# Attention-branch gate projection moved out of the Strassen stream and into attention as filler work, with pools, slots and banks rebalanced

A Trainium2 kernel in Tile, reviewed for correctness before it was run.

## The reference

~~~python
import jax, jax.numpy as jnp
from jax import lax
import numpy as np
D_MODEL = 1024
BATCH = 1
SEQ = 1024
DEPTH = 2
N_HEADS = D_MODEL // 128
QK_NOPE_DIM = 64
QK_ROPE_DIM = 32
QK_HEAD_DIM = QK_NOPE_DIM + QK_ROPE_DIM
V_HEAD_DIM = 64
ATTN_WIDTH = N_HEADS * V_HEAD_DIM
Q_LORA_RANK = D_MODEL // 4
KV_LORA_RANK = D_MODEL // 4
ROPE_THETA = 10000.0
Q_BLOCK = 128
FOURIER_WIDTH = D_MODEL // 2
FOURIER_GROUP_DIM = 128
N_FOURIER_GROUPS = FOURIER_WIDTH // FOURIER_GROUP_DIM
N_BRANCHES = 2
NORM_EPS = 1e-6
IN_WIDTH = (Q_LORA_RANK + KV_LORA_RANK + QK_ROPE_DIM + ATTN_WIDTH
            + 2 * FOURIER_WIDTH + N_BRANCHES * D_MODEL)
kernel_name = "hybrid_mla_fourier_gated_encoder"
def _rms_norm(x, g):
    xf = x.astype(jnp.float32)
    y = xf * lax.rsqrt(jnp.mean(xf * xf, axis=-1, keepdims=True) + NORM_EPS)
    return (y * g.astype(jnp.float32)).astype(x.dtype)
def _rope_tables(seq_len, dtype):
    half = QK_ROPE_DIM // 2
    inv_freq = ROPE_THETA ** (-jnp.arange(half, dtype=jnp.float32) / half)
    pos = jnp.arange(seq_len, dtype=jnp.float32)
    ang = pos[:, None] * inv_freq[None, :]
    return jnp.cos(ang).astype(dtype), jnp.sin(ang).astype(dtype)
def _apply_rope(x, cos, sin):
    half = QK_ROPE_DIM // 2
    x1, x2 = x[..., :half], x[..., half:]
    c, s = cos[:, None, :], sin[:, None, :]
    return jnp.concatenate([x1 * c - x2 * s, x2 * c + x1 * s], axis=-1)
def _split_in(p):
    sizes = [Q_LORA_RANK, KV_LORA_RANK, QK_ROPE_DIM, ATTN_WIDTH,
             FOURIER_WIDTH, FOURIER_WIDTH, D_MODEL]
    idx = []
    acc = 0
    for s in sizes:
        acc += s
        idx.append(acc)
    return jnp.split(p, idx, axis=-1)
def _bidirectional_attention(q, k, v):
    b, h, s, dk = q.shape
    nb = s // Q_BLOCK
    scale = QK_HEAD_DIM ** -0.5
    qb = q.reshape(b, h, nb, Q_BLOCK, dk).transpose(2, 0, 1, 3, 4)
    def one_block(q_blk):
        sc = jnp.einsum('bhqd,bhkd->bhqk', q_blk, k).astype(jnp.float32) * scale
        p = jax.nn.softmax(sc, axis=-1)
        return jnp.einsum('bhqk,bhkd->bhqd', p.astype(v.dtype), v)
    o = lax.map(one_block, qb)
    return o.transpose(1, 2, 0, 3, 4).reshape(b, h, s, V_HEAD_DIM)
def _mla_branch(c_q, c_kv, k_pe, q_latent_g, kv_latent_g, w_uq, w_ukv,
                q_head_g, k_head_g, cos, sin):
    b, s, _ = c_q.shape
    q = (_rms_norm(c_q, q_latent_g) @ w_uq).reshape(b, s, N_HEADS, QK_HEAD_DIM)
    kv = (_rms_norm(c_kv, kv_latent_g) @ w_ukv).reshape(b, s, N_HEADS, QK_NOPE_DIM + V_HEAD_DIM)
    k_nope, v = kv[..., :QK_NOPE_DIM], kv[..., QK_NOPE_DIM:]
    k_pe_h = jnp.broadcast_to(k_pe[:, :, None, :], (b, s, N_HEADS, QK_ROPE_DIM))
    k = jnp.concatenate([k_nope, k_pe_h], axis=-1)
    q = _rms_norm(q, q_head_g)
    k = _rms_norm(k, k_head_g)
    q = jnp.concatenate([q[..., :QK_NOPE_DIM], _apply_rope(q[..., QK_NOPE_DIM:], cos, sin)], axis=-1)
    k = jnp.concatenate([k[..., :QK_NOPE_DIM], _apply_rope(k[..., QK_NOPE_DIM:], cos, sin)], axis=-1)
    o = _bidirectional_attention(q.transpose(0, 2, 1, 3), k.transpose(0, 2, 1, 3),
                                 v.transpose(0, 2, 1, 3))
    return o.transpose(0, 2, 1, 3).reshape(b, s, ATTN_WIDTH)
def _fourier_branch(u):
    b, s, _ = u.shape
    ug = u.astype(jnp.float32).reshape(b, s, N_FOURIER_GROUPS, FOURIER_GROUP_DIM)
    f = jnp.real(jnp.fft.fft2(ug, axes=(1, 3), norm='ortho'))
    return f.reshape(b, s, FOURIER_WIDTH).astype(u.dtype)
def setup_inputs(seed: int = 0) -> dict:
    key = jax.random.key(seed)
    ks = jax.random.split(key, 14)
    L, D = DEPTH, D_MODEL
    def nrm(k, shape, fan_in):
        return jax.random.normal(k, shape, jnp.float32) * fan_in ** -0.5
    def gain(k, shape):
        return 1.0 + 0.05 * jax.random.normal(k, shape, jnp.float32)
    return {
        "x": jax.random.normal(ks[0], (BATCH, SEQ, D), jnp.float32),
        "norm_g": gain(ks[1], (L, D)),
        "w_in": nrm(ks[2], (L, D, IN_WIDTH), D),
        "q_latent_g": gain(ks[3], (L, Q_LORA_RANK)),
        "kv_latent_g": gain(ks[4], (L, KV_LORA_RANK)),
        "w_uq": nrm(ks[5], (L, Q_LORA_RANK, N_HEADS * QK_HEAD_DIM), Q_LORA_RANK),
        "w_ukv": nrm(ks[6], (L, KV_LORA_RANK, N_HEADS * (QK_NOPE_DIM + V_HEAD_DIM)), KV_LORA_RANK),
        "q_head_g": gain(ks[7], (L, QK_HEAD_DIM)),
        "k_head_g": gain(ks[8], (L, QK_HEAD_DIM)),
        "w_attn_proj": nrm(ks[9], (L, ATTN_WIDTH, D), ATTN_WIDTH),
        "w_fourier_proj": nrm(ks[10], (L, FOURIER_WIDTH, D), FOURIER_WIDTH),
        "b_merge": 0.1 * jax.random.normal(ks[11], (L, N_BRANCHES, D), jnp.float32),
        "w_out": nrm(ks[12], (L, D, D), D) * (2 * DEPTH) ** -0.5,
    }
def reference(x, norm_g, w_in, q_latent_g, kv_latent_g, w_uq, w_ukv, q_head_g,
              k_head_g, w_attn_proj, w_fourier_proj, b_merge, w_out):
    _, s, _ = x.shape
    cos, sin = _rope_tables(s, x.dtype)
    for l in range(DEPTH):
        h = _rms_norm(x, norm_g[l])
        p = h @ w_in[l]
        c_q, c_kv, k_pe, z_a, u_f, z_f, g_a, g_f = _split_in(p)
        o_a = _mla_branch(c_q, c_kv, k_pe, q_latent_g[l], kv_latent_g[l], w_uq[l], w_ukv[l],
                          q_head_g[l], k_head_g[l], cos, sin)
        y_a = (o_a * jax.nn.silu(z_a)) @ w_attn_proj[l]
        y_f = (_fourier_branch(u_f) * jax.nn.silu(z_f)) @ w_fourier_proj[l]
        m = (jax.nn.sigmoid(g_a + b_merge[l, 0]) * y_a
             + jax.nn.sigmoid(g_f + b_merge[l, 1]) * y_f)
        x = x + m @ w_out[l]
    return x
_drawn_inputs = setup_inputs
def setup_inputs(seed=0):
    import zlib
    import numpy as np
    out = dict(_drawn_inputs(seed))
    spreads = {}
    factors = {'norm_g': 4.523,
     'q_latent_g': 8.0,
     'kv_latent_g': 8.0,
     'w_uq': 3.629,
     'w_ukv': 3.277,
     'q_head_g': 8.0,
     'k_head_g': 8.0,
     'w_attn_proj': 3.274,
     'b_merge': 8.0}
    for name, (base, spread) in spreads.items():
        noise = np.random.default_rng([zlib.crc32(name.encode()), seed]).standard_normal(out[name].shape)
        drawn = base * np.exp(spread * noise) if base else spread * noise
        out[name] = __import__('jax').numpy.asarray(drawn.astype(out[name].dtype))
    for name, factor in factors.items():
        out[name] = (out[name] * factor).astype(out[name].dtype)
    return out
~~~

## The kernel before

This version passed the check below.

Parts that the change does not touch are left out, as marked.

~~~python
from contextlib import ExitStack
import numpy as np
import concourse.bacc as bacc
import concourse.bass as bass
import concourse.tile as tile
from concourse import mybir
from concourse.bass_utils import run_bass_kernel_spmd
from concourse.masks import make_identity
F32 = mybir.dt.float32
F32R = mybir.dt.float32r
AF = mybir.ActivationFunctionType
ALU = mybir.AluOpType
AX = mybir.AxisListType
L, D, S, P = 2, 1024, 1024, 128
H, NOPE, ROPE, DK, DV = 8, 64, 32, 96, 64
KD = D // P
ST = S // P
NG = 4
EPS = 1e-6
CW = 544
KV = 2 * DV + ROPE
POOL_K = (0, 2, 4)
D1, D2 = 2, 4
B_ST = 3
F_PRE = (1, 1)
F_C = (0, 1, 0, 0, 0, 1, 0, 0)
F_LAT = (2, 2)
F_Q = (0, 1, 0, 1, 0, 1, 0, 1)
F_KV = (0, 0, 0, 1, 0, 1, 0, 0)
AHEAD, BEHIND = 3, 2
B11, T2, B21, T3, T1, T4, B22 = range(7)
B_P, B_E, B_PT, B_KT, B_PF, B_S = (8, 8), 6, 4, 2, 2, 5
ORD = "SVV"
SEQ = ('u z0 T F0 z1 C0 G0 F1 z2 C1 F2 G1 C2 F3 z3 M C3 G2 G3', 'u z0 T F0 z1 C0 G0 F1 z2 C1 F2 G1 C2 F3 z3 G2 M C3 G3')
U0, ZF0, GA0, GF0 = 4, 8, 12, 20
def f(ap):
    return ap.bitcast(F32)
class Trunk:
    def __init__(self, ctx, tc, io):
        self.tc, self.nc, self.io = tc, tc.nc, io
        nc = self.nc
        self.ps_ctx = None
        pool = lambda name, bufs, **k: ctx.enter_context(tc.tile_pool(name=name, bufs=bufs, **k))
        self.const = pool("const", 1, side="left")
        self.wp = pool("wp", 1, side="left")
        self.io_p = pool("stage", B_ST, side="left")
        self.psum("p0")
        self.dram = pool("spill", 1, space=bass.MemoryType.DRAM)
        d = lambda name, shape: self.dram.tile(shape, F32, name=name)
# ... lines 50 to 60 left out
        self.rb = c.tile([P, S], F32, name="rb")
        make_identity(nc, self.rb[:, 0:P])
        self.identr = c.tile([P, P], F32R, name="identr")
        nc.vector.tensor_copy(self.identr, self.rb[:, 0:P])
        self.ident = f(self.identr)
        self.ones = c.tile([P, 1], F32, name="ones")
        nc.vector.memset(self.ones, 1.0)
        warm = c.tile([P, 1], F32, name="warm")
        nc.scalar.activation(warm, self.ones, AF.Square)
        self.mhalf = c.tile([P, 64], F32, name="mhalf")
        nc.gpsimd.memset(self.mhalf, -0.5)
        self.ng = c.tile([P, L, KD], F32, name="ng")
        nc.sync.dma_start(self.ng, io["norm_g"].rearrange("l p k -> p l k"))
        self.r = c.tile([P, ST], F32, name="r")
    def constants(self):
        nc, io, c = self.nc, self.io, self.const
        self.qlg = c.tile([P, L, 2], F32, name="qlg")
        nc.sync.dma_start(self.qlg, io["q_latent_g"].rearrange("l p k -> p l k"))
        self.kvlg = c.tile([P, L, 2], F32, name="kvlg")
        nc.sync.dma_start(self.kvlg, io["kv_latent_g"].rearrange("l p k -> p l k"))
        self.bm = c.tile([P, L, 2, KD], F32, name="bm")
        nc.sync.dma_start(self.bm, io["b_merge"].rearrange("l p b k -> p l b k"))
        self.hg = c.tile([P, L, 2], F32, name="hg")
# ... lines 84 to 86 left out
        self.rg = c.tile([P, L, 2, ROPE], F32, name="rg")
# ... lines 88 to 90 left out
        self.cs = c.tile([P, 2, ST, 16], F32, name="cs")
        nc.sync.dma_start(self.cs, io["rope"].rearrange("j p t d -> p j t d"))
    def psum(self, name, tr=1, fl=3):
# ... lines 94 to 97 left out
        self.ps = self.ps_ctx.enter_context(self.tc.tile_pool(name=name, bufs=2, space=bass.MemoryType.PSUM))
    def mm_ps(self, name):
        return self.ps.tile([P, 1024], F32, tag="mm", name=name)
    def tr_ps(self, name):
        return self.ps.tile([P, 512], F32, tag="tr", bufs=self.tr_n, name=name)
    def pv_ps(self, name):
        if not self.attn:
            return self.fl_ps(name)
        return self.ps.tile([P, 512], F32, tag="pv", bufs=1, name=name)
    def fl_ps(self, name):
        return self.ps.tile([P, 512], F32, tag="fl", bufs=self.fl_n, name=name)
    def stage(self, src, name):
        t = self.io_p.tile([P, S], F32, tag="st", name=name)
        if src is not None:
            self.nc.sync.dma_start(t, src)
        return t
    def split_pool(self, src, hi, lo):
# ... lines 115 to 119 left out
        nc.scalar.activation(hi, src, AF.Copy)
        nc.vector.tensor_tensor(lo, src, f(hi), op=ALU.subtract)
    def raw(self, src, n, name):
        t = self.wp.tile([P, 1024], F32, tag="raw", bufs=3, name=name)
        self.nc.sync.dma_start(t[:, :n], src)
        return t
    def op_tiles(self, name):
        return [self.wp.tile([P, 512], F32R, tag=t, bufs=4, name=f"{name}_{t}") for t in ("hi", "lo")]
    def wtile(self, src, n, name, width=P):
        raw = self.raw(src, n * width, f"{name}_r")
        out = []
        for j in range(0, n * width, 512):
            hi, lo = self.op_tiles(f"{name}{j}")
            self.split_pool(raw[:, j:j + 512], hi, lo)
            out += [(hi[:, k:k + width], lo[:, k:k + width]) for k in range(0, 512, width)]
        return out
    def wmat(self, pool, src, shape, step, name):
        nc = self.nc
        hi = pool.tile(shape, F32R, name=f"{name}_h")
        lo = pool.tile(shape, F32R, name=f"{name}_l")
        for k in range(0, shape[1], step):
            raw = self.wp.tile([P, 1024], F32, tag="raw", bufs=3, name=f"{name}_r{k}")
            r = raw[:, :step * shape[2]].rearrange("p (k m) -> p k m", k=step)
            nc.sync.dma_start(r, src[:, k:k + step, :])
            nc.scalar.activation(hi[:, k:k + step, :], r, AF.Copy)
            nc.vector.tensor_tensor(lo[:, k:k + step, :], r, f(hi[:, k:k + step, :]), op=ALU.subtract)
        return hi, lo
    def mm3(self, out, pairs):
        n = len(pairs)
        for i, (ah, al, bh, bl) in enumerate(pairs):
            self.nc.tensor.matmul(out, ah, bh, start=(i == 0), stop=False)
            self.nc.tensor.matmul(out, ah, bl, start=False, stop=False)
            self.nc.tensor.matmul(out, al, bh, start=False, stop=(i == n - 1))
    def fmc(self, ps, w, rhs, K, c):
        cs = slice(c * 512, c * 512 + 512)
        self.mm3(ps, [(*w[k], rhs[0][:, k, cs], rhs[1][:, k, cs]) for k in range(K)])
    def fm(self, w, rhs, K, name):
        ps = self.mm_ps(name)
# ... lines 158 to 160 left out
    def fm_part(self, ps, w, rhs, ks, K):
        for c in range(2):
            cs = slice(c * 512, c * 512 + 512)
            for k in ks:
# ... lines 165 to 167 left out
                self.nc.tensor.matmul(ps[:, cs], wh, rhs[1][:, k, cs], start=False, stop=(k == K - 1))
    def evac(self, ps, hi, lo, scale=None):
        nc = self.nc
        if scale is None:
# ... lines 172 to 176 left out
    def rstd(self, out, ss, n):
# ... lines 178 to 182 left out
        nc.gpsimd.tensor_tensor(out, ss, self.mhalf[:, :w], op=ALU.pow)
    def fill(self, n=1):
        for _ in range(n):
            if self.filler is not None:
                next(self.filler, None)
    def feed(self, l, t, xt, pool, xg):
# ... lines 189 to 192 left out
        if t == 0:
            self.acc = pool.tile([P, S], F32, tag="acc", bufs=1, name="acc")
            nc.scalar.activation(self.acc, xt, AF.Square)
        else:
            sq = pool.tile([P, S], F32, tag="sq", bufs=1, name=f"sq{t}")
            nc.scalar.activation(sq, xt, AF.Square)
            nc.vector.tensor_tensor(self.acc, self.acc, sq, op=ALU.add)
    def norm(self, pool):
# ... lines 201 to 204 left out
        ss = pool.tile([P, ST], F32, tag="ss", bufs=1, name="ss")
# ... lines 206 to 215 left out
    def tables(self, pool):
        nc = self.nc
        w = {"chan": 256, "pe": 516, "po": 512, "qo": 512, "qe": 512}
        t = pool.tile([P, 2, sum(w.values())], F32R, name="tables")
        nc.gpsimd.dma_start(t, self.io["tables"])
        alt = pool.tile([1, 1, 258], F32R, name="t_alt")
# ... lines 222 to 226 left out
        return out
    def u_products(self, l, i, xg, feed=None):
        nc = self.nc
        if i == 0:
# ... lines 231 to 255 left out
    def folded_u(self, l, xg, fp, fold):
        nc = self.nc
        mult, add, sub = ALU.mult, ALU.add, ALU.subtract
        for i in range(2):
# ... lines 260 to 262 left out
            t = lambda j, n: fp.tile([P, 512], F32, tag=f"h{j}", name=f"{n}{i}")
            r = [self.r[:, 2 * j + i:2 * j + i + 1] for j in range(4)]
            V = nc.vector
# ... lines 266 to 272 left out
            y = fp.tile([P, 4, 512], F32, tag="fy", name=f"fy{i}")
# ... lines 274 to 291 left out
    def fourier(self, g, fold, T, pool, mid):
        nc = self.nc
        add, sub = ALU.add, ALU.subtract
        V = nc.vector
        fh, fl = [self.part(fold, g, j) for j in range(2)]
        def pos(out, kind, tab, extra=False):
            tb = tab.rearrange("p j (k n) -> p j k n", k=2)
            if extra:
# ... lines 300 to 306 left out
        A = [pool.tile([P, 2, 2, P], F32R, tag=f"h{j}", name=f"A{j}_{g}") for j in range(2)]
        B = [pool.tile([P, 2, 2, P], F32R, tag=f"h{j + 2}", name=f"B{j}_{g}") for j in range(2)]
# ... lines 309 to 322 left out
    def channels(self, g, AB, T, pool, mid):
        nc = self.nc
        add, sub = ALU.add, ALU.subtract
        V = nc.vector
        A, B = AB
# ... lines 328 to 334 left out
        qs = pool.tile([P, 512], F32, tag="qs", name=f"qs{g}")
# ... lines 336 to 338 left out
        F = pool.tile([P, S], F32, tag="F", bufs=2, name=f"F{g}")
# ... lines 340 to 342 left out
    def gate(self, g, F, z, mid, gF):
        nc = self.nc
        V = nc.vector
# ... lines 346 to 350 left out
    def middle(self, m_ps, pool, mid, gF):
        nc = self.nc
        V = nc.vector
        G = pool.tile([P, NG, 2], F32, tag="G", name="G")
# ... lines 355 to 361 left out
    def phase_a(self, l, xg, fp, gF):
        nc, io = self.nc, self.io
        mult = ALU.mult
        T = None
        fold = [self.slot(f"fold{g}") for g in range(NG)]
        mid = [fp.tile([P, NG], F32R, name=f"mid{j}") for j in range(2)]
        mid += [fp.tile([P, NG], F32, name="mid2"), fp.tile([P, NG, 2], F32, name="mid3")]
        def make_z(g):
            ps = self.fm(self.wtile(io["w_fm"][l, ZF0 + g], KD, f"wz{g}"), xg, KD, f"zf{g}")
            z = fp.tile([P, S], F32, tag="z", bufs=2, name=f"zs{g}")
# ... lines 372 to 378 left out
        for step in SEQ[l].split():
# ... lines 380 to 384 left out
            elif kind == "T":
                T = self.tables(fp)
# ... lines 387 to 398 left out
        self.middle(m_ps, fp, mid, gF)
    def gate_a(self, l, t, xg, bank):
        nc, io = self.nc, self.io
        w = self.wtile(io["w_fm"][l, t], KD, f"waa{l}{t}")
        s = self.stage(None, f"saa{l}{t}")
        for c in range(2):
            cs = slice(c * 512, c * 512 + 512)
            ps = bank(f"aa{l}{t}{c}")
            self.fmc(ps, w, xg, KD, c)
            nc.vector.tensor_tensor(s[:, cs], ps, self.rb[:, cs], op=ALU.mult)
            if c == 1:
                e = self.stage(None, f"e{l}{t}")
                nc.scalar.activation(e, s, AF.Sigmoid)
                nc.gpsimd.tensor_tensor(s, s, e, op=ALU.mult)
                nc.sync.dma_start(self.za_d[t], s)
            yield
    def fill_b(self, l, xg, gF):
        nc, io = self.nc, self.io
        yield from self.gate_a(l, 0, xg, self.fl_ps)
        for t in range(KD):
            w = self.wtile(io["w_fp"][l, t], NG, f"wyf{l}{t}")
            s = self.stage(None, f"syf{l}{t}")
            for c in range(2):
                cs = slice(c * 512, c * 512 + 512)
                ps = self.fl_ps(f"yf{l}{t}{c}")
                self.mm3(ps, [(*w[k], gF[k][:, 0, cs], gF[k][:, 1, cs]) for k in range(NG)])
                nc.scalar.activation(s[:, cs], ps, AF.Copy)
                if c:
                    nc.sync.dma_start(self.mf_d[t], s)
                yield
        yield from self.gate_a(l, 1, xg, self.fl_ps)
    def mix(self, l, k, y0, y1):
        nc = self.nc
        sub = ALU.subtract
# ... lines 433 to 438 left out
        nc.gpsimd.tensor_tensor(b21, b21, b22, op=sub)
        for i, t in ((T2, b22), (T3, b12), (T1, b11), (T4, b21)):
            self.split_fast(t, self.X[i][0][:, k], self.X[i][1][:, k])
    def gates(self, l, xg, x_ctx, res_d):
        tc, nc = self.tc, self.nc
        xs, os = self.xs, self.os
        self.psum(f"pc{l}", 2)
        self.hd_ctx = ExitStack()
        self.hp = self.hd_ctx.enter_context(tc.tile_pool(name=f"hd{l}", bufs=1, side=os))
        self.load_head(0)
        t1 = self.hd_ctx.enter_context(tc.tile_pool(name=f"T14{l}", bufs=1, side=os))
        half = lambda k0, c: [x[:, k0:k0 + 4, c * 512:c * 512 + 512] for x in xg]
        self.X = {B11: half(0, 0), B21: half(4, 0), B22: half(4, 1)}
        mk = lambda p, i: [p.tile([P, 4, 512], F32R, name=f"X{i}{j}_{l}") for j in range(2)]
        self.X |= {i: mk(t1, i) for i in (T1, T4)}
        t_ctx = ExitStack()
        t2 = t_ctx.enter_context(tc.tile_pool(name=f"T23{l}", bufs=1, side=os))
        self.X |= {i: mk(t2, i) for i in (T2, T3)}
        early = []
        def turn():
            t_ctx.close()
            self.ep = self.hd_ctx.enter_context(tc.tile_pool(name=f"early{l}", bufs=2, side=os))
            st = {}
            early.append(st)
            early.append(self.prep(l, 0, 0, st))
            early.append(self.prep(l, 0, 1, st))
        with tc.tile_pool(name=f"ct{l}", bufs=1, side=xs) as cp:
            jobs = [("gf", GF0 + 2 * i) for i in range(4)] + [("ga", GA0 + 2 * i) for i in range(4)]
            stream = self.stream(l, jobs, cp, turn)
            next(stream)
            std = (x for t in (2, 3) for x in self.gate_a(l, t, xg, self.tr_ps))
            for k in range(4):
                y = [cp.tile([P, S], F32, tag="ct", bufs=4, name=f"y{l}{k}{j}") for j in range(2)]
                for j in range(2):
                    nc.sync.dma_start(y[j], res_d[k + 4 * j])
                self.mix(l, k, *y)
                next(std)
            for _ in std:
                pass
            for _ in stream:
                pass
        x_ctx.close()
        return early
    def stream(self, l, jobs, cp, turn):
        nc, io = self.nc, self.io
        add, sub = ALU.add, ALU.subtract
        J = len(jobs)
        steps = [(0, 0), (0, 2), (1, 0), (1, 2)]
        steps += [(j, i) for j in range(J) for i in ((1, 3, 4, 5, 6) if j < 2 else range(7))]
        loads = [s for s in steps if s[1] < 2]
        last = {(j, r): max(steps.index((j, i)) for i in ((0, 1, 2) if r == 0 else (1, 5))) for j in range(J) for r in range(2)}
        R, ops, sums, banks, tiles, due = {}, {}, {}, {}, {}, []
        bank = lambda tag, name: self.ps.tile([P, 512], F32, tag=tag, bufs=2, name=name)
        def pump(n):
            while len(R) < len(loads) and (len(R) < 3 or last[loads[len(R) - 3]] < n):
                j, i = loads[len(R)]
                R[j, i] = self.raw(io["w_fm"][l, jobs[j][1] + i], S, f"wf{l}{j}{i}")
        def prep(n):
            if n >= len(steps):
                return
            pump(n)
            j, i = steps[n]
            half = lambda r, h: R[j, r][:, h * 512:h * 512 + 512]
            if i == 1:
                s1, s2, s3, s4 = sums[j] = [cp.tile([P, 512], F32, tag=f"s{m}", name=f"S{m}_{l}{j}") for m in range(1, 5)]
# ... lines 504 to 507 left out
            if i in (0, 2, 5):
                src = half(i == 5, i != 0)
            else:
                src = sums[j][(None, 1, None, 2, 0, None, 3)[i]]
            ops[n] = self.op_tiles(f"A{l}{j}{i}")
            self.split_fast(src, *ops[n])
            pump(n + 1)
        def finish(j, m, t):
            kind, t0 = jobs[j]
            g = kind == "gf"
            n = t0 + m - (GF0 if g else GA0)
            nc.scalar.activation(t, t, AF.Sigmoid, bias=self.bm[:, l, int(g), n:n + 1])
            nc.sync.dma_start((self.gf_d if g else self.ga_d)[n], t)
        for n in range(AHEAD):
            prep(n)
        yield
        V = nc.vector
        lo, hi = slice(0, 512), slice(512, 1024)
        for n, (j, i) in enumerate(steps):
            prep(n + AHEAD)
            tag = ("b1", "bx", "b1", "bx", "bz", "bx", "bz")[i]
            fresh = i in (0, 1, 4)
# ... lines 530 to 534 left out
            for k in range(4):
                ks = slice(k * P, k * P + P)
                nc.tensor.matmul(b, ah[:, ks], bh[:, k, :], start=(fresh and k == 0), stop=False, skip_group_check=True)
                nc.tensor.matmul(b, ah[:, ks], bl[:, k, :], start=False, stop=False, skip_group_check=True)
                nc.tensor.matmul(b, al[:, ks], bh[:, k, :], start=False, stop=(k == 3), skip_group_check=True)
            if i == 0 or (i == 2 and j < 2):
                m = int(i == 0)
                tiles[j, m] = cp.tile([P, S], F32, tag="ct", bufs=4, name=f"c{l}{j}{m}")
# ... lines 543 to 545 left out
            elif i == 1:
                if j >= 2:
                    a = tiles[j, 0] = cp.tile([P, S], F32, tag="ct", bufs=4, name=f"c{l}{j}0")
                V.tensor_tensor(a[:, hi], b, t[:, lo], op=add)
            elif i == 2:
                V.tensor_tensor(a[:, lo], b, self.rb[:, lo], op=ALU.mult)
            elif i == 3:
                V.tensor_tensor(t[:, hi], b, t[:, lo], op=add)
            elif i == 4:
                V.tensor_tensor(t[:, hi], b, t[:, hi], op=add)
            elif i == 5:
                V.tensor_tensor(t[:, lo], b, t[:, lo], op=add)
            else:
                V.tensor_tensor(a[:, hi], b, a[:, hi], op=add)
            if i > 3:
                x, cs = (a, hi) if i == 6 else (t, lo if i == 5 else hi)
                due.append((n + BEHIND - 1, lambda x=x, cs=cs: nc.gpsimd.tensor_tensor(x[:, cs], x[:, cs], self.rb[:, cs], op=ALU.mult)))
                if i > 4:
                    due.append((n + BEHIND, lambda j=j, m=int(i == 5), x=x: finish(j, m, x)))
            while due and due[0][0] <= n:
                due.pop(0)[1]()
            if (j, i) == (J - 1, 3):
                turn()
            yield
        for _, do in due:
            do()
    def load_c(self, l, half):
        a, n = ((0, 256), (256, 288))[half]
        ctx = ExitStack()
        pool = ctx.enter_context(self.tc.tile_pool(name=f"wc{l}{half}", bufs=1, side=self.os))
        self.w_c = self.wmat(pool, self.io["w_c"][l][:, :, a:a + n], [P, KD, n], 2, f"wc{half}")
        return ctx
    def latent(self, l, half, xg, w_pool, lat, cp, cb):
        tc, nc, io = self.tc, self.nc, self.io
        n = (256, 288)[half]
        ss = cp.tile([P, ST], F32, name=f"ssc{half}")
        rr = cp.tile([P, ST], F32, name=f"rrc{half}")
        wh, wl = self.w_c
        for t in range(ST):
            ts = slice(t * P, (t + 1) * P)
            ps = self.mm_ps(f"c{half}{t}")[:, :n]
            for k in range(KD):
# ... lines 588 to 591 left out
            sq = cp.tile([P, 256], F32, tag="sqc", bufs=2, name=f"sqc{half}{t}")
# ... lines 593 to 619 left out
    def queries(self, l, lat, up):
# ... lines 621 to 623 left out
        for t in range(ST):
# ... lines 625 to 631 left out
            Q = up.tile([P, 2, 4, DK], F32, tag="Q", bufs=2, name=f"Q{t}")
            sq = up.tile([P, 2, 4, DK], F32, tag="sq", bufs=1, name=f"sqq{t}")
# ... lines 634 to 636 left out
            tmp = up.tile([P, 2, 4, ROPE], F32, tag="tmp", bufs=2, name=f"tq{t}")
# ... lines 638 to 641 left out
            ss = up.tile([P, 2, H], F32, tag="ssq", bufs=2, name=f"ssq{t}")
# ... lines 643 to 648 left out
    def keys(self, l, lat, up, kpe, ssk):
# ... lines 650 to 652 left out
        for t in range(ST):
# ... lines 654 to 660 left out
            R = up.tile([P, H, KV], F32, tag="KV", bufs=2, name=f"KV{t}")
            nc.scalar.activation(R[:, :, 0:128], pv, AF.Copy)
            kn = R[:, :, DV:DV + NOPE]
            sq = up.tile([P, H, NOPE], F32, tag="sq", bufs=1, name=f"sqk{t}")
            nc.scalar.activation(sq, pv[:, :, DV:128], AF.Square)
            ss = up.tile([P, 2, H], F32, tag="ssk", bufs=2, name=f"ssk{t}")
            nc.vector.tensor_reduce(ss[:, 0], sq, axis=AX.X, op=add)
            nc.vector.tensor_scalar(ss[:, 0], ss[:, 0], ssk[:, t:t + 1], None, op0=add)
            self.rstd(ss[:, 1], ss[:, 0], DK)
            rk = ss[:, 1].unsqueeze(2)
            nc.vector.tensor_tensor(kn, kn, rk.broadcast_to([P, H, NOPE]), op=mult)
            nc.gpsimd.tensor_tensor(R[:, :, 128:KV], kpe[:, t, :].unsqueeze(1).broadcast_to([P, H, ROPE]), rk.broadcast_to([P, H, ROPE]), op=mult)
            nc.sync.dma_start(self.kv_d[:, t], R)
            self.fill(F_KV[t])
    def layer(self, l, xg, x_ctx, res_d, out_d):
        tc, nc, io = self.tc, self.nc, self.io
        sub, mult, add = ALU.subtract, ALU.mult, ALU.add
        self.xs, self.os = (("right", "left"), ("left", "right"))[l % 2]
        xs, os = self.xs, self.os
        g_ctx = ExitStack()
        gp = g_ctx.enter_context(tc.tile_pool(name=f"g{l}", bufs=1, side=os))
        self.slot = lambda name: gp.tile([P, 2, S], F32R, tag="slot", bufs=NG, name=f"{name}_{l}")
        gF = []
        with tc.tile_pool(name=f"fo{l}", bufs=1, side=os) as fp:
            self.phase_a(l, xg, fp, gF)
        self.filler = self.fill_b(l, xg, gF)
        with tc.tile_pool(name=f"b{l}", bufs=1, side=xs) as bp:
            rt = self.rt = bp.tile([P, 4, ST, ROPE], F32, name="rt")
            self.rope_tables(l)
            kpe = bp.tile([P, ST, ROPE], F32, name="kpe")
            ssk = bp.tile([P, ST], F32, name="ssk")
            for half in range(2):
                if half == 0:
                    self.fill(F_PRE[0])
                    wcp = self.load_c(l, 0)
                else:
                    self.fill(F_PRE[1])
                with tc.tile_pool(name=f"lat{l}{half}", bufs=1, side=xs) as lp:
                    lat = [lp.tile([P, 2, S], F32R, name=f"lat{half}{j}") for j in range(2)]
                    with tc.tile_pool(name=f"c{l}{half}", bufs=1, side=xs) as cp:
                        cb = cp.tile([P, ST, 288], F32, name=f"cb{half}")
                        self.latent(l, half, xg, wcp, lat, cp, cb)
                        if half == 0:
                            wcp = self.load_c(l, 1)
                        if half:
                            kp = cb[:, :, 256:288]
                            tmp = cp.tile([P, ST, ROPE], F32, name="ktmp")
# ... lines 708 to 713 left out
                    with tc.tile_pool(name=f"u{l}{half}", bufs=1, side=xs) as up:
                        if half == 0:
                            self.queries(l, lat, up)
                        else:
                            self.keys(l, lat, up, kpe, ssk)
        for _ in self.filler:
            pass
        g_ctx.close()
        self.filler = None
        early = self.gates(l, xg, x_ctx, res_d)
        s_ctx = ExitStack()
        sp = s_ctx.enter_context(tc.tile_pool(name=f"s{l}", bufs=1, side=xs))
        sum_e = sp.tile([P, H, ST, 2], F32, name="sum_e")
        ap = s_ctx.enter_context(tc.tile_pool(name=f"at{l}", bufs=2, side=xs))
        self.psum(f"pa{l}", 2, 2)
        og = self.attention(l, ap, sum_e, early)
        s_ctx.close()
        self.hd_ctx.close()
        return og
    def load_head(self, h):
        nc, ap = self.nc, self.hp
        Qh = ap.tile([P, ST, DK], F32R, tag="Qh", bufs=1, name=f"Qh{h}")
        nc.sync.dma_start(f(Qh), self.q_d[:, :, h, :])
        KVh = ap.tile([P, ST, KV], F32R, tag="KVh", bufs=1, name=f"KVh{h}")
        nc.sync.dma_start(f(KVh), self.kv_d[:, :, h, :])
        self.loaded = Qh, KVh
    def prep(self, l, h, c, st):
        nc, ap = self.nc, self.ep
        if c == 0:
            Qh, KVh = self.loaded
            V = ap.tile([P, ST, 2 * DV], F32R, tag="V", name=f"V{h}")
            self.split_pool(f(KVh)[:, :, 0:DV], V[:, :, 0:DV], V[:, :, DV:2 * DV])
            kT = [ap.tile([DK, S], F32R, tag=f"kT{j}", bufs=B_KT, name=f"kT{j}_{h}") for j in range(2)]
            for cc in range(2):
                cs = slice(cc * 512, cc * 512 + 512)
                tp = self.tr_ps(f"kt{h}{cc}")
                for j in range(4):
                    nc.tensor.transpose(tp[:DK, j * P:(j + 1) * P].bitcast(F32R), KVh[:, cc * 4 + j, DV:KV], self.identr)
                self.evac(tp[:DK], kT[0][:, cs], kT[1][:, cs], self.hg[:DK, l, 1:2])
            st[h] = Qh, kT, V
        qT = [ap.tile([DK, 512], F32R, tag=f"qT{j}", name=f"qT{j}_{h}{c}") for j in range(2)]
        if c == 1 and h + 1 < H:
            self.load_head(h + 1)
        tp = self.tr_ps(f"qt{h}{c}")
        for j in range(4):
            nc.tensor.transpose(tp[:DK, j * P:(j + 1) * P].bitcast(F32R), st[h][0][:, c * 4 + j, :], self.identr)
        self.evac(tp[:DK], qT[0], qT[1], self.hg[:DK, l, 0:1])
        return {"h": h, "c": c, "qT": qT, "kT": st[h][1], "V": st[h][2], "P": []}
    def scores(self, u, j, ap, sum_e):
        nc = self.nc
        h, c, qT, kT = u["h"], u["c"], u["qT"], u["kT"]
        t = c * 4 + j
        js = slice(j * P, (j + 1) * P)
        halves = []
        nm2 = ap.tile([P, 2], F32, tag="nm2", bufs=4, name=f"nm2{h}{t}")
        for kc in range(2):
            ks = slice(kc * 512, kc * 512 + 512)
            s_ps = self.ps.tile([P, 512], F32, tag="s", bufs=B_S, name=f"s{h}{t}{kc}")
            self.mm3(s_ps, [(qT[0][:, js], qT[1][:, js], kT[0][:, ks], kT[1][:, ks])])
            nc.vector.tensor_reduce(nm2[:, kc:kc + 1], s_ps, axis=AX.X, op=ALU.max)
            halves.append(s_ps)
        nm = ap.tile([P, 1], F32, tag="nm", bufs=4, name=f"nm{h}{t}")
        nc.vector.tensor_reduce(nm, nm2, axis=AX.X, op=ALU.max, negate=True)
        moved = []
        for kc in range(2):
            e = ap.tile([P, 512], F32, tag="E", bufs=B_E, name=f"E{h}{t}{kc}")
            nc.scalar.activation(e, halves[kc], AF.Exp, bias=nm, accum_out=sum_e[:, h, t, kc:kc + 1])
            pt = ap.tile([P, 512], F32R, tag=f"P{kc}", bufs=B_P[kc], name=f"P{h}{t}{kc}")
# ... lines 782 to 784 left out
    def values(self, u, k, ap):
# ... lines 786 to 789 left out
        if k < ST:
# ... lines 791 to 793 left out
            pT = [ap.tile([P, 512], F32R, tag=f"pT{j}", bufs=B_PT, name=f"pT{j}_{h}{c}{k}") for j in range(2)]
        last = k == ST
        for kk, q, at in [x for x in u["due"] if last or x[2] <= k]:
            nc.tensor.matmul(u["o"], u["V"][:, kk, :], q[0], start=(u["n"] == 0), stop=False)
            u["n"] += 1
            nc.tensor.matmul(u["o"], u["V"][:, kk, :], q[1], start=False, stop=(u["n"] == ST))
        u["due"] = [x for x in u["due"] if not (last or x[2] <= k)]
        if k < ST:
            if k in POOL_K:
                pf = ap.tile([P, 512], F32, tag="pf", bufs=B_PF, name=f"pf{h}{c}{k}")
                nc.scalar.activation(pf, tp, AF.Copy)
                self.split_pool(pf, pT[0], pT[1])
                u["due"].append((k, pT, k + D2))
            else:
                self.evac(tp, pT[0], pT[1])
                u["due"].append((k, pT, k + D1))
    def attention(self, l, ap, sum_e, early):
        nc = self.nc
        units = [(h, c) for h in range(H) for c in range(2)]
        st, cur, second = early
        for j in range(4):
            self.scores(cur, j, ap, sum_e)
        oU = None
        for i, (h, c) in enumerate(units):
            nxt = None
            if i + 1 < len(units):
                nxt = second if i == 0 else self.prep(l, *units[i + 1], st)
            for j in range(4):
                k = 2 * j
                for what in ORD:
                    if what == "S" and nxt:
                        self.scores(nxt, j, ap, sum_e)
                    elif what == "V":
                        self.values(cur, k, ap)
                        k += 1
            self.values(cur, ST, ap)
            cs = slice(c * 512, c * 512 + 512)
            hh, hp = h % 2, h // 2
            if hh == 0 and c == 0:
                oU = ap.tile([P, S], F32, tag="oU", bufs=1, name=f"oU{hp}")
            o_ps = cur["o"]
            mine = slice(hh * DV, (hh + 1) * DV)
            rest = slice((1 - hh) * DV, (2 - hh) * DV)
            nc.scalar.activation(oU[mine, cs], o_ps[rest, :], AF.Copy)
            nc.vector.tensor_tensor(oU[mine, cs], o_ps[mine, :], oU[mine, cs], op=ALU.add)
            if hh and c:
                rinv = ap.tile([P, 2, ST], F32, tag="rinv", name=f"rinv{hp}")
                sv = sum_e[:, 2 * hp:2 * hp + 2]
                nc.vector.tensor_tensor(rinv, sv[:, :, :, 0], sv[:, :, :, 1], op=ALU.add)
                nc.vector.reciprocal(rinv, rinv)
                za = self.stage(self.za_d[hp], f"za{hp}")
                R = self.stage(None, f"R{hp}").rearrange("p (t j d) -> p t j d", t=ST, j=2)
                nc.gpsimd.tensor_scalar(R, rinv.rearrange("p j t -> p t j").unsqueeze(3).broadcast_to([P, ST, 2, DV]), 1.0, 1.0, op0=ALU.mult, op1=ALU.mult)
                for cc in range(2):
                    ccs = slice(cc * 512, cc * 512 + 512)
                    tp = self.tr_ps(f"rb{hp}{cc}")
                    for j in range(4):
                        nc.tensor.transpose(tp[:, j * P:(j + 1) * P], R[:, cc * 4 + j].rearrange("p j d -> p (j d)"), self.ident)
                    nc.vector.tensor_tensor(oU[:, ccs], tp, oU[:, ccs], op=ALU.mult)
                    nc.gpsimd.tensor_tensor(za[:, ccs], za[:, ccs], oU[:, ccs], op=ALU.mult)
                if hp < H // 2 - 1:
                    nc.sync.dma_start(self.og_d[hp], za)
            cur = nxt
        return za
    def merge(self, l, og3, x_ctx, res_d, out_d):
        tc, nc, io = self.tc, self.nc, self.io
        sub, mult, add = ALU.subtract, ALU.mult, ALU.add
        self.psum(f"pm{l}")
        xs, os = self.xs, self.os
        m_ctx = ExitStack()
        mp = m_ctx.enter_context(tc.tile_pool(name=f"m{l}", bufs=1, side=xs))
        with tc.tile_pool(name=f"og{l}", bufs=1, side=os) as op_:
            oG = [op_.tile([P, 4, S], F32R, name=f"oG{j}") for j in range(2)]
            mT = [mp.tile([P, KD, S], F32R, name=f"mT{j}") for j in range(2)]
            for t in range(4):
                o = self.stage(self.og_d[t], f"og{t}") if t < 3 else og3
                nc.scalar.activation(oG[0][:, t, :], o, AF.Copy)
                nc.vector.tensor_tensor(oG[1][:, t, :], o, f(oG[0][:, t, :]), op=sub)
            opened = {}
            def ya(t, ks):
                if t not in opened:
                    opened[t] = self.mm_ps(f"ya{t}"), self.wtile(io["w_ap"][l, t], 4, f"wa{l}{t}")
                self.fm_part(*opened[t], oG, ks, 4)
            for t in range(2):
                ya(t, range(3))
            for t in range(KD):
                sa, sf = [op_.tile([P, S], F32, tag=n, bufs=2, name=f"{n}{l}{t}") for n in ("sa", "sf")]
                nc.sync.dma_start(sa, self.ga_d[t])
                nc.sync.dma_start(sf, self.gf_d[t])
                mf = self.stage(self.mf_d[t], f"mfl{t}")
                ya(t, (3,) if t < 2 else range(4))
                ps = opened[t][0]
                nc.gpsimd.tensor_tensor(mf, mf, sf, op=mult)
                nc.vector.tensor_tensor(sa, ps, sa, op=mult)
                nc.vector.tensor_tensor(sa, sa, mf, op=add)
                nc.scalar.activation(mT[0][:, t, :], sa, AF.Copy)
                nc.vector.tensor_tensor(mT[1][:, t, :], sa, f(mT[0][:, t, :]), op=sub)
        last = l + 1 == L
        n_ctx = ExitStack()
        if not last:
            xp = n_ctx.enter_context(tc.tile_pool(name=f"x{l + 1}", bufs=1, side=os))
            xg = [xp.tile([P, KD, S], F32R, name=f"xg{l + 1}{j}") for j in range(2)]
        with tc.tile_pool(name=f"xo{l}", bufs=1, side=xs) as op_:
            for t in range(KD):
                xr = self.stage(res_d[t], f"xr{t}")
                w = self.wtile(io["w_o"][l, t], KD, f"wo{t}")
                if t == 0:
                    ps = self.mm_ps("xo0")
                    self.fm_part(ps, w, mT, range(KD - 1), KD)
                    self.fm_part(ps, w, mT, (KD - 1,), KD)
                else:
                    ps = self.fm(w, mT, KD, f"xo{t}")
                dst = out_d[t] if last else self.x1_d[t]
                for cs in (slice(0, 512), slice(512, S)) if last and t == KD - 1 else (slice(0, S),):
                    nc.vector.tensor_tensor(xr[:, cs], ps[:, cs], xr[:, cs], op=add)
                    nc.sync.dma_start(dst[:, cs], xr[:, cs])
                if not last:
                    self.feed(l + 1, t, xr, op_, xg)
            if not last:
                self.norm(op_)
        m_ctx.close()
        return None if last else (xg, n_ctx)
    def run(self):
        tc, nc, io = self.tc, self.nc, self.io
        x_ctx = ExitStack()
        xp = x_ctx.enter_context(tc.tile_pool(name="x0", bufs=1, side="right"))
        xg = [xp.tile([P, KD, S], F32R, name=f"xg0{j}") for j in range(2)]
        raw = self.wp.tile([P, 1024], F32, tag="raw", bufs=3, name="wu0_r")
        self.first["u"] = [self.op_tiles(f"wu0{k}") for k in range(2)]
        def load_wu(k):
            cs = slice(k * 512, k * 512 + 512)
            nc.sync.dma_start(raw[:, cs], io["w_u"][0, 0][:, cs])
            self.split_fast(raw[:, cs], *self.first["u"][k])
        load_wu(0)
        with tc.tile_pool(name="x0s", bufs=1, side="left") as p:
            def feed(k):
                t = p.tile([P, S], F32, tag="x", bufs=8, name=f"x{k}")
                nc.sync.dma_start(t, io["xT"][k])
                if k == 0:
                    load_wu(1)
# ... lines 934 to 950 left out
ORDER = _order()
# ... lines 952 to 1005 left out
def kernel(**inputs):
# ... lines 1007 to 1010 left out
    io = {k: nc.dram_tensor(f"in_{k}", a.shape, mybir.dt.from_np(a.dtype), kind="ExternalInput").ap() for k, a in arrays.items()}
    io["out"] = nc.dram_tensor("out_0", (KD, P, S), F32, kind="ExternalOutput").ap()
# ... lines 1013 to 1019 left out
~~~

## The change

The attention phase leaves gaps on the tensor engine, so the eight tiles of the `g_a` projection are taken out of the Strassen stream and emitted as plain three-pass matmuls by a generator, `fill_a`, stepped at points listed in `F_ATT`. The sigmoid with its bias moves to `merge`, which keeps it out of the attention phase. The normalised input `xg` stays resident through attention, and part of the space comes from fewer `P` and `E` slots and a smaller `raw` ring; fewer score banks make room for the filler's PSUM banks. The `z_a` and `y_f` filler is reordered so that three `z_a` tiles fit in the latent phases and only one remains beside the stream.

~~~diff
--- before.py
+++ after.py
@@ -25,13 +25,14 @@
 F_PRE = (1, 1)
 F_C = (0, 1, 0, 0, 0, 1, 0, 0)
 F_LAT = (2, 2)
 F_Q = (0, 1, 0, 1, 0, 1, 0, 1)
-F_KV = (0, 0, 0, 1, 0, 1, 0, 0)
+F_KV = (0, 0, 0, 2, 0, 2, 0, 0)
+F_ATT = (0, 0, 0, 0, 1, 0, 0, 0, 0, 0, 0, 0, 0, 0, 0, 1, 0, 0, 0, 0, 0, 1, 0, 0, 0, 1, 0, 0, 0, 1, 0, 0, 0, 1, 0, 0, 0, 0, 0, 0, 0, 1, 0, 0, 0, 1, 0, 0, 0, 1, 0, 0, 0, 0, 0, 0, 0, 1, 0, 0, 0, 0, 0, 1)
 AHEAD, BEHIND = 3, 2
 B11, T2, B21, T3, T1, T4, B22 = range(7)
-B_P, B_E, B_PT, B_KT, B_PF, B_S = (8, 8), 6, 4, 2, 2, 5
-ORD = "SVV"
+B_P, B_E, B_PT, B_KT, B_PF, B_S = (6, 8), 4, 4, 2, 2, 3
+ORD = "SFVV"
 SEQ = ('u z0 T F0 z1 C0 G0 F1 z2 C1 F2 G1 C2 F3 z3 M C3 G2 G3', 'u z0 T F0 z1 C0 G0 F1 z2 C1 F2 G1 C2 F3 z3 G2 M C3 G3')
 U0, ZF0, GA0, GF0 = 4, 8, 12, 20
 def f(ap):
     return ap.bitcast(F32)
@@ -119,9 +120,9 @@
         nc = self.nc
         nc.scalar.activation(hi, src, AF.Copy)
         nc.vector.tensor_tensor(lo, src, f(hi), op=ALU.subtract)
     def raw(self, src, n, name):
-        t = self.wp.tile([P, 1024], F32, tag="raw", bufs=3, name=name)
+        t = self.wp.tile([P, 1024], F32, tag="raw", bufs=2, name=name)
         self.nc.sync.dma_start(t[:, :n], src)
         return t
     def op_tiles(self, name):
         return [self.wp.tile([P, 512], F32R, tag=t, bufs=4, name=f"{name}_{t}") for t in ("hi", "lo")]
@@ -137,9 +138,9 @@
         nc = self.nc
         hi = pool.tile(shape, F32R, name=f"{name}_h")
         lo = pool.tile(shape, F32R, name=f"{name}_l")
         for k in range(0, shape[1], step):
-            raw = self.wp.tile([P, 1024], F32, tag="raw", bufs=3, name=f"{name}_r{k}")
+            raw = self.wp.tile([P, 1024], F32, tag="raw", bufs=2, name=f"{name}_r{k}")
             r = raw[:, :step * shape[2]].rearrange("p (k m) -> p k m", k=step)
             nc.sync.dma_start(r, src[:, k:k + step, :])
             nc.scalar.activation(hi[:, k:k + step, :], r, AF.Copy)
             nc.vector.tensor_tensor(lo[:, k:k + step, :], r, f(hi[:, k:k + step, :]), op=ALU.subtract)
@@ -413,10 +414,9 @@
                 nc.sync.dma_start(self.za_d[t], s)
             yield
     def fill_b(self, l, xg, gF):
         nc, io = self.nc, self.io
-        yield from self.gate_a(l, 0, xg, self.fl_ps)
-        for t in range(KD):
+        def yf(t):
             w = self.wtile(io["w_fp"][l, t], NG, f"wyf{l}{t}")
             s = self.stage(None, f"syf{l}{t}")
             for c in range(2):
                 cs = slice(c * 512, c * 512 + 512)
@@ -425,9 +425,28 @@
                 nc.scalar.activation(s[:, cs], ps, AF.Copy)
                 if c:
                     nc.sync.dma_start(self.mf_d[t], s)
                 yield
-        yield from self.gate_a(l, 1, xg, self.fl_ps)
+        for what in "yyyyaayyyya":
+            if what == "y":
+                yield from yf(self.n_y)
+                self.n_y += 1
+            else:
+                yield from self.gate_a(l, self.n_a, xg, self.fl_ps)
+                self.n_a += 1
+    def fill_a(self, l, xg):
+        nc, io = self.nc, self.io
+        for t in range(KD):
+            w = self.wtile(io["w_fm"][l, GA0 + t], KD, f"wga{l}{t}")
+            s = self.stage(None, f"sga{l}{t}")
+            for c in range(2):
+                cs = slice(c * 512, c * 512 + 512)
+                ps = self.fl_ps(f"ga{l}{t}{c}")
+                self.fmc(ps, w, xg, KD, c)
+                nc.vector.tensor_tensor(s[:, cs], ps, self.rb[:, cs], op=ALU.mult)
+                if c == 1:
+                    nc.sync.dma_start(self.ga_d[t], s)
+                yield
     def mix(self, l, k, y0, y1):
         nc = self.nc
         sub = ALU.subtract
         for y, t in ((y0, k), (y1, k + 4)):
@@ -438,49 +457,34 @@
         nc.gpsimd.tensor_tensor(b22, b22, b11, op=sub)
         nc.gpsimd.tensor_tensor(b21, b21, b22, op=sub)
         for i, t in ((T2, b22), (T3, b12), (T1, b11), (T4, b21)):
             self.split_fast(t, self.X[i][0][:, k], self.X[i][1][:, k])
-    def gates(self, l, xg, x_ctx, res_d):
+    def gates(self, l, xg, res_d):
         tc, nc = self.tc, self.nc
-        xs, os = self.xs, self.os
         self.psum(f"pc{l}", 2)
-        self.hd_ctx = ExitStack()
-        self.hp = self.hd_ctx.enter_context(tc.tile_pool(name=f"hd{l}", bufs=1, side=os))
-        self.load_head(0)
-        t1 = self.hd_ctx.enter_context(tc.tile_pool(name=f"T14{l}", bufs=1, side=os))
         half = lambda k0, c: [x[:, k0:k0 + 4, c * 512:c * 512 + 512] for x in xg]
         self.X = {B11: half(0, 0), B21: half(4, 0), B22: half(4, 1)}
-        mk = lambda p, i: [p.tile([P, 4, 512], F32R, name=f"X{i}{j}_{l}") for j in range(2)]
-        self.X |= {i: mk(t1, i) for i in (T1, T4)}
-        t_ctx = ExitStack()
-        t2 = t_ctx.enter_context(tc.tile_pool(name=f"T23{l}", bufs=1, side=os))
-        self.X |= {i: mk(t2, i) for i in (T2, T3)}
-        early = []
-        def turn():
-            t_ctx.close()
-            self.ep = self.hd_ctx.enter_context(tc.tile_pool(name=f"early{l}", bufs=2, side=os))
-            st = {}
-            early.append(st)
-            early.append(self.prep(l, 0, 0, st))
-            early.append(self.prep(l, 0, 1, st))
-        with tc.tile_pool(name=f"ct{l}", bufs=1, side=xs) as cp:
-            jobs = [("gf", GF0 + 2 * i) for i in range(4)] + [("ga", GA0 + 2 * i) for i in range(4)]
-            stream = self.stream(l, jobs, cp, turn)
-            next(stream)
-            std = (x for t in (2, 3) for x in self.gate_a(l, t, xg, self.tr_ps))
-            for k in range(4):
+        with tc.tile_pool(name=f"T{l}", bufs=1, side=self.os) as tp, tc.tile_pool(name=f"ct{l}", bufs=1, side=self.xs) as cp:
+            self.X |= {i: [tp.tile([P, 4, 512], F32R, name=f"X{i}{j}_{l}") for j in range(2)] for i in (T2, T3, T1, T4)}
+            stream = self.stream(l, [GF0 + 2 * i for i in range(4)], cp)
+            std = self.gate_a(l, 3, xg, self.tr_ps)
+            def mix(k):
                 y = [cp.tile([P, S], F32, tag="ct", bufs=4, name=f"y{l}{k}{j}") for j in range(2)]
                 for j in range(2):
                     nc.sync.dma_start(y[j], res_d[k + 4 * j])
                 self.mix(l, k, *y)
-                next(std)
+            next(std)
+            mix(0)
+            next(std)
+            next(stream)
+            mix(1)
+            mix(2)
+            mix(3)
             for _ in std:
                 pass
             for _ in stream:
                 pass
-        x_ctx.close()
-        return early
-    def stream(self, l, jobs, cp, turn):
+    def stream(self, l, jobs, cp):
         nc, io = self.nc, self.io
         add, sub = ALU.add, ALU.subtract
         J = len(jobs)
         steps = [(0, 0), (0, 2), (1, 0), (1, 2)]
@@ -491,9 +495,10 @@
         bank = lambda tag, name: self.ps.tile([P, 512], F32, tag=tag, bufs=2, name=name)
         def pump(n):
             while len(R) < len(loads) and (len(R) < 3 or last[loads[len(R) - 3]] < n):
                 j, i = loads[len(R)]
-                R[j, i] = self.raw(io["w_fm"][l, jobs[j][1] + i], S, f"wf{l}{j}{i}")
+                R[j, i] = cp.tile([P, S], F32, tag="R", bufs=3, name=f"wf{l}{j}{i}")
+                nc.sync.dma_start(R[j, i], io["w_fm"][l, jobs[j] + i])
         def prep(n):
             if n >= len(steps):
                 return
             pump(n)
@@ -512,13 +517,11 @@
             ops[n] = self.op_tiles(f"A{l}{j}{i}")
             self.split_fast(src, *ops[n])
             pump(n + 1)
         def finish(j, m, t):
-            kind, t0 = jobs[j]
-            g = kind == "gf"
-            n = t0 + m - (GF0 if g else GA0)
-            nc.scalar.activation(t, t, AF.Sigmoid, bias=self.bm[:, l, int(g), n:n + 1])
-            nc.sync.dma_start((self.gf_d if g else self.ga_d)[n], t)
+            n = jobs[j] + m - GF0
+            nc.scalar.activation(t, t, AF.Sigmoid, bias=self.bm[:, l, 1, n:n + 1])
+            nc.sync.dma_start(self.gf_d[n], t)
         for n in range(AHEAD):
             prep(n)
         yield
         V = nc.vector
@@ -563,10 +566,8 @@
                 if i > 4:
                     due.append((n + BEHIND, lambda j=j, m=int(i == 5), x=x: finish(j, m, x)))
             while due and due[0][0] <= n:
                 due.pop(0)[1]()
-            if (j, i) == (J - 1, 3):
-                turn()
             yield
         for _, do in due:
             do()
     def load_c(self, l, half):
@@ -682,8 +683,9 @@
         self.slot = lambda name: gp.tile([P, 2, S], F32R, tag="slot", bufs=NG, name=f"{name}_{l}")
         gF = []
         with tc.tile_pool(name=f"fo{l}", bufs=1, side=os) as fp:
             self.phase_a(l, xg, fp, gF)
+        self.n_y = self.n_a = 0
         self.filler = self.fill_b(l, xg, gF)
         with tc.tile_pool(name=f"b{l}", bufs=1, side=xs) as bp:
             rt = self.rt = bp.tile([P, 4, ST, ROPE], F32, name="rt")
             self.rope_tables(l)
@@ -719,27 +721,29 @@
         for _ in self.filler:
             pass
         g_ctx.close()
         self.filler = None
-        early = self.gates(l, xg, x_ctx, res_d)
+        self.gates(l, xg, res_d)
         s_ctx = ExitStack()
         sp = s_ctx.enter_context(tc.tile_pool(name=f"s{l}", bufs=1, side=xs))
         sum_e = sp.tile([P, H, ST, 2], F32, name="sum_e")
         ap = s_ctx.enter_context(tc.tile_pool(name=f"at{l}", bufs=2, side=xs))
+        self.filler = self.fill_a(l, xg)
         self.psum(f"pa{l}", 2, 2)
-        og = self.attention(l, ap, sum_e, early)
+        self.load_head(0, ap)
+        self.fill(2)
+        og = self.attention(l, ap, sum_e)
         s_ctx.close()
-        self.hd_ctx.close()
         return og
-    def load_head(self, h):
-        nc, ap = self.nc, self.hp
+    def load_head(self, h, ap):
+        nc = self.nc
         Qh = ap.tile([P, ST, DK], F32R, tag="Qh", bufs=1, name=f"Qh{h}")
         nc.sync.dma_start(f(Qh), self.q_d[:, :, h, :])
         KVh = ap.tile([P, ST, KV], F32R, tag="KVh", bufs=1, name=f"KVh{h}")
         nc.sync.dma_start(f(KVh), self.kv_d[:, :, h, :])
         self.loaded = Qh, KVh
-    def prep(self, l, h, c, st):
-        nc, ap = self.nc, self.ep
+    def prep(self, l, h, c, ap, st):
+        nc = self.nc
         if c == 0:
             Qh, KVh = self.loaded
             V = ap.tile([P, ST, 2 * DV], F32R, tag="V", name=f"V{h}")
             self.split_pool(f(KVh)[:, :, 0:DV], V[:, :, 0:DV], V[:, :, DV:2 * DV])
@@ -749,17 +753,17 @@
                 tp = self.tr_ps(f"kt{h}{cc}")
                 for j in range(4):
                     nc.tensor.transpose(tp[:DK, j * P:(j + 1) * P].bitcast(F32R), KVh[:, cc * 4 + j, DV:KV], self.identr)
                 self.evac(tp[:DK], kT[0][:, cs], kT[1][:, cs], self.hg[:DK, l, 1:2])
-            st[h] = Qh, kT, V
+            st["Q"], st["kT"], st["V"] = Qh, kT, V
         qT = [ap.tile([DK, 512], F32R, tag=f"qT{j}", name=f"qT{j}_{h}{c}") for j in range(2)]
         if c == 1 and h + 1 < H:
-            self.load_head(h + 1)
+            self.load_head(h + 1, ap)
         tp = self.tr_ps(f"qt{h}{c}")
         for j in range(4):
-            nc.tensor.transpose(tp[:DK, j * P:(j + 1) * P].bitcast(F32R), st[h][0][:, c * 4 + j, :], self.identr)
+            nc.tensor.transpose(tp[:DK, j * P:(j + 1) * P].bitcast(F32R), st["Q"][:, c * 4 + j, :], self.identr)
         self.evac(tp[:DK], qT[0], qT[1], self.hg[:DK, l, 0:1])
-        return {"h": h, "c": c, "qT": qT, "kT": st[h][1], "V": st[h][2], "P": []}
+        return {"h": h, "c": c, "qT": qT, "kT": st["kT"], "V": st["V"], "P": []}
     def scores(self, u, j, ap, sum_e):
         nc = self.nc
         h, c, qT, kT = u["h"], u["c"], u["qT"], u["kT"]
         t = c * 4 + j
@@ -806,27 +810,28 @@
                 u["due"].append((k, pT, k + D2))
             else:
                 self.evac(tp, pT[0], pT[1])
                 u["due"].append((k, pT, k + D1))
-    def attention(self, l, ap, sum_e, early):
+    def attention(self, l, ap, sum_e):
         nc = self.nc
         units = [(h, c) for h in range(H) for c in range(2)]
-        st, cur, second = early
+        st = {}
+        cur = self.prep(l, 0, 0, ap, st)
         for j in range(4):
             self.scores(cur, j, ap, sum_e)
         oU = None
         for i, (h, c) in enumerate(units):
-            nxt = None
-            if i + 1 < len(units):
-                nxt = second if i == 0 else self.prep(l, *units[i + 1], st)
+            nxt = self.prep(l, *units[i + 1], ap, st) if i + 1 < len(units) else None
             for j in range(4):
                 k = 2 * j
                 for what in ORD:
                     if what == "S" and nxt:
                         self.scores(nxt, j, ap, sum_e)
                     elif what == "V":
                         self.values(cur, k, ap)
                         k += 1
+                    elif what == "F":
+                        self.fill(F_ATT[4 * i + j])
             self.values(cur, ST, ap)
             cs = slice(c * 512, c * 512 + 512)
             hh, hp = h % 2, h // 2
             if hh == 0 and c == 0:
@@ -859,8 +864,9 @@
         tc, nc, io = self.tc, self.nc, self.io
         sub, mult, add = ALU.subtract, ALU.mult, ALU.add
         self.psum(f"pm{l}")
         xs, os = self.xs, self.os
+        x_ctx.close()
         m_ctx = ExitStack()
         mp = m_ctx.enter_context(tc.tile_pool(name=f"m{l}", bufs=1, side=xs))
         with tc.tile_pool(name=f"og{l}", bufs=1, side=os) as op_:
             oG = [op_.tile([P, 4, S], F32R, name=f"oG{j}") for j in range(2)]
@@ -879,8 +885,9 @@
             for t in range(KD):
                 sa, sf = [op_.tile([P, S], F32, tag=n, bufs=2, name=f"{n}{l}{t}") for n in ("sa", "sf")]
                 nc.sync.dma_start(sa, self.ga_d[t])
                 nc.sync.dma_start(sf, self.gf_d[t])
+                nc.scalar.activation(sa, sa, AF.Sigmoid, bias=self.bm[:, l, 0, t:t + 1])
                 mf = self.stage(self.mf_d[t], f"mfl{t}")
                 ya(t, (3,) if t < 2 else range(4))
                 ps = opened[t][0]
                 nc.gpsimd.tensor_tensor(mf, mf, sf, op=mult)
@@ -917,9 +924,9 @@
         tc, nc, io = self.tc, self.nc, self.io
         x_ctx = ExitStack()
         xp = x_ctx.enter_context(tc.tile_pool(name="x0", bufs=1, side="right"))
         xg = [xp.tile([P, KD, S], F32R, name=f"xg0{j}") for j in range(2)]
-        raw = self.wp.tile([P, 1024], F32, tag="raw", bufs=3, name="wu0_r")
+        raw = self.wp.tile([P, 1024], F32, tag="raw", bufs=2, name="wu0_r")
         self.first["u"] = [self.op_tiles(f"wu0{k}") for k in range(2)]
         def load_wu(k):
             cs = slice(k * 512, k * 512 + 512)
             nc.sync.dma_start(raw[:, cs], io["w_u"][0, 0][:, cs])
~~~

## The check

The check is the build for the chip, then a run in the instruction-level simulator with its race detector on. The run must end, and the outputs must be finite and agree with the reference within bounds. The ways it can end:

A. it passes
B. a data race: two accesses to the same memory (SBUF, PSUM or DRAM) that nothing orders, a PSUM bank conflict among them
C. a semaphore race: a wait that different increments can meet, or an increment or clear that is not ordered with a wait and can change what the wait sees
D. deadlock or hang: instructions wait on each other for ever, whether the build finds the cycle, the simulator stops, or the run times out
E. NaN or inf turns up in an output or on the way
F. wrong values: finite, but they differ from the reference by more than the check allows
G. a read of memory that was never written or still holds another tile's data, or an access out of bounds
H. the build refuses the kernel: no space, an operand or instruction that the hardware rules do not allow, or a check of the builder such as low-precision accumulation
I. the chip stops the program with an error

## The review, before the run

**Filler coverage.** `fill_a` runs `for t in range(KD)` with `for c in range(2)` and one `yield` per half, so it holds 16 steps. The store `nc.sync.dma_start(self.ga_d[t], s)` comes only at `c == 1`.

The steps are driven by `self.fill(2)` and by `self.fill(F_ATT[4 * i + j])`, each of the 64 entries used once. The ones in `F_ATT` stand at 4, 15, 21, 25, 29, 33, 41, 45, 49, 57 and 63. That is 11, so `next` runs 13 times.

Thirteen steps finish t = 0..5 and half 0 of t = 6. Half 1 of t = 6 and all of t = 7 are never emitted.

`fill_b` is followed by `for _ in self.filler: pass`. After `og = self.attention(l, ap, sum_e)` comes `s_ctx.close()` and `return og`, with no drain. `merge` does not drain either; it closes `x_ctx`. The left-out lines are unlikely to drain it, since the old version ran attention with `self.filler = None`.

`merge` still loads all eight: `nc.sync.dma_start(sa, self.ga_d[t])`. The old stream wrote all of `ga_d`; now nothing writes `ga_d[6]` or `ga_d[7]` in either layer. The spill memory there is unwritten, hence NaN in the simulator. That memory is loaded into `sa`, which feeds `nc.scalar.activation(sa, sa, AF.Sigmoid, ...)`, the multiply by `ps`, and `mT`. The `w_o` matmul contracts over all eight `mT` tiles, so every element of x1 depends on `ga_d[6]` and `ga_d[7]`. This place deserves the least trust.

**SBUF.** The skill's SBUF page leaves about 208 KiB per partition. In attention: const about 6.8 KB, `wp` 24,576, stage 12,288, `xg` 65,536, `at` about 102,800, `sum_e` 512. The total is about 212,480. It fits by a few hundred bytes, provided the left-out lines hold no further tile. The gates phase comes to about 211,600, as before: `R` adds 12 KiB, while `raw` gives back 4 KiB and the head buffers 8 KiB.

**PSUM.** Attention uses s 3, tr 2, pv 1 and fl 2, which is the eight banks of the skill's PSUM page. The gates phase uses b1, bx, bz and tr at two each, also eight.

**Slots.**
- `P0`: the current unit's four tiles live through key tile 3 and the next unit adds two by then, so six suffice. `P1` lives to key tile 7 and needs 4 + 4 = 8. Both match `B_P`.
- Scores hold two s banks at once out of three; the following one waits only on an earlier exp.
- Stage: an open `s` plus `za` and `R` is three, equal to `B_ST`.
- `Qh` with one buffer is reloaded before the last transposes in code order. The transposes do not depend on the reload, and the old version did the same.
- `hi`/`lo` have four slots. The `gate_a` pair is fully used before the stream's third operand needs a slot.
- `R` with `bufs=3` matches the limit in `pump`.

**Pool order.** `xg` sits under `s` and `at` on side xs, and both close before `x_ctx.close()` in `merge`. The sequence is LIFO in both layers.

**Z gates and the remaining stream.** `"yyyyaayyyya"` has eight y and three a, and gates does tile 3, so `za_d` and `mf_d` are complete. Four jobs cover `gf_d[0..7]`; `bm[:, l, 1]` is the old index. `mix(0..3)` is emitted before the stream's matmuls.

**Numerics.** `fill_a` uses the same weight layout and `rb` scaling as `gate_a`. `rb` is not rewritten until the next layer. Bias index 0 in `merge` is the right one.

**Ordering.** Tile tracks the DRAM and on-chip tiles, and no manual semaphore is added. No new race is visible.

The unwritten tiles could instead be reported as an uninitialised read, or give finite wrong values if the spill memory happened to be finite. NaN is the likeliest first sign.

A 0.08, B 0.02, C 0.01, D 0.03, E 0.57, F 0.07, G 0.16, H 0.05, I 0.01

Forecast: E.

## The result

The version produced NaN or inf.

~~~text
NonfiniteError: ga_d_71 has 131072 nan elements, 100%
~~~

## The repair

A later version passed the same check. Against the failing version:

~~~diff
--- before.py
+++ after.py
@@ -857,18 +857,20 @@
                     nc.vector.tensor_tensor(oU[:, ccs], tp, oU[:, ccs], op=ALU.mult)
                     nc.gpsimd.tensor_tensor(za[:, ccs], za[:, ccs], oU[:, ccs], op=ALU.mult)
                 if hp < H // 2 - 1:
                     nc.sync.dma_start(self.og_d[hp], za)
             cur = nxt
         return za
     def merge(self, l, og3, x_ctx, res_d, out_d):
         tc, nc, io = self.tc, self.nc, self.io
         sub, mult, add = ALU.subtract, ALU.mult, ALU.add
+        for _ in self.filler:
+            pass
         self.psum(f"pm{l}")
         xs, os = self.xs, self.os
         x_ctx.close()
         m_ctx = ExitStack()
         mp = m_ctx.enter_context(tc.tile_pool(name=f"m{l}", bufs=1, side=xs))
         with tc.tile_pool(name=f"og{l}", bufs=1, side=os) as op_:
             oG = [op_.tile([P, 4, S], F32R, name=f"oG{j}") for j in range(2)]
             mT = [mp.tile([P, KD, S], F32R, name=f"mT{j}") for j in range(2)]
             for t in range(4):
~~~

## Why

The fault is a count that falls short, with nothing after it to make up the difference. `fill_a` walks `for t in range(KD)` and, inside it, `for c in range(2)`, with one `yield` per half. That makes 8 × 2 = 16 steps. The only line that puts a result into DRAM, `nc.sync.dma_start(self.ga_d[t], s)`, stands under `if c == 1:`, so a tile is stored only by its second step.

Two places advance the generator. `self.fill(2)` in `layer` makes two steps. `self.fill(F_ATT[4 * i + j])` in `attention` uses each of the 64 entries once, for 16 units of four trips. Eleven of those entries are 1 (indices 4, 15, 21, 25, 29, 33, 41, 45, 49, 57 and 63) and the rest are 0. The total is 13.

Twelve steps finish t = 0 to 5, and the thirteenth computes the first half of t = 6 into an on-chip stage tile. The second half of t = 6 and both halves of t = 7 are never emitted, so neither `ga_d[6]` nor `ga_d[7]` is stored, in layer 0 or in layer 1.

Python raises nothing here: a generator left unfinished is simply dropped. The other filler, `fill_b`, is followed by `for _ in self.filler:` / `pass`. No such drain follows `og = self.attention(l, ap, sum_e)`.

`merge` loads all eight tiles with `nc.sync.dma_start(sa, self.ga_d[t])`. Before the change the stream's `finish` wrote every `ga_d` tile. After it, two of the eight are never written, and the simulator fills unwritten memory with NaN.

The message agrees: `ga_d_71 has 131072 nan elements, 100%`. 131072 is 128 × 1024, one whole [P, S] tile. It is entirely NaN, as a tile that was never stored would be, even t = 6, whose computed half stayed on chip.

The repair adds a drain, `for _ in self.filler:` / `pass`, at the top of `merge`. It emits the three missing steps, and with them the stores of `ga_d[6]` and `ga_d[7]`, ahead of the loads.

Its place matters. It precedes `self.psum(f"pm{l}")`, so `fl_ps` still allocates from the attention phase's PSUM pool. It precedes `x_ctx.close()`, so `xg`, which `fmc` reads, is still held. The pools closed by `s_ctx.close()` are not used by `fill_a`, which takes its weights from `wp` and its output tile from the stage pool.

This is a cure and not a silencing: the missing values are computed, and the repaired version passed the comparison with the reference. The repair has no other lines. The pool, bank, `F_KV` and sigmoid moves of the change were kept as they were.

Three more steps in `F_ATT` would also reach 16 (not run), but then the step counts alone (`fill(2)` plus the table) would carry correctness.

The evidence does not settle whether the digits in `ga_d_71` name an index or a running number, which of the two tiles was reported, or in which layer. It also does not show what the drained steps cost in time.

## On a chip

The fault would do harm on a chip too: by the code, nothing in the kernel stores `ga_d[6]` or `ga_d[7]`, so a quarter of the attention gate would come from whatever bytes that DRAM held, and `w_o` would spread the damage over every output tile. Nothing shown says what those bytes would be, so whether the result is finite is open; the wrong gate itself follows from the code.

## The review in hindsight

The review was right in cause and letter. The deciding step was to count both sides of the generator: 16 steps offered, "That is 11, so `next` runs 13 times", then to note that the store waits for `c == 1`, which turns three missing steps into two missing tiles.

The second step was to look for a drain after `attention` and to compare it with the one that `fill_b` has. Its reading of the left-out lines, that they would hardly drain a filler which used to be `None` during attention, was an inference, and it was marked as one. The repair, which adds the drain inside `merge`, bears it out.

It also weighed an uninitialised read against NaN and chose the form the tool reported. It followed the unwritten data through the sigmoid and `w_o` to the outputs, while the message names the spill tile itself, so that path was not needed for the verdict.

## What to carry to other kernels

When work moves into a generator that is stepped from a schedule table, add up the table's steps and any other calls that advance the generator, compare the sum with the generator's yields, then look for a drain before the first consumer. Note which yield the store precedes, since a short count can leave a whole tile unwritten even though half of it was computed. Put the drain before the pools and inputs that the remaining steps use are closed or replaced, as this repair does.
